# A change to a kernel

A Trainium2 kernel in raw Bass. Each change is traced through the code before it is run; then its result is given, and at the end why.

## The inputs

From the reference program:

~~~python
D_MODEL = 2048
BATCH = 1
SEQ = 256
DEPTH = 1
DA_HEADS = 4
DA_HD = 64
DA_W = DA_HEADS * 2 * DA_HD
SW_HEADS = 8
SW_KV = 2
SW_HD = 64
WINDOW = 128
SW_QW = SW_HEADS * SW_HD
SW_KW = SW_KV * SW_HD
MB_HEADS = 8
MB_HD = 64
MB_W = MB_HEADS * MB_HD
MB_BLOCK = 256
MB_TOPK = 3
MB_CHUNK = 32
Q_BLOCK = 128
N_BUCKETS = 32
MAX_DIST = 128
N_ATT_HEADS = DA_HEADS + SW_HEADS + MB_HEADS
N_BRANCH = 3
IN_W = 3 * DA_W + SW_QW + 2 * SW_KW + 3 * MB_W + N_BRANCH * D_MODEL
D_FF = 5632
CONV_W = 3
EPS = 1e-6
DEPTH_2 = 2
N_MIXERS = 2
GRID_W = 64
N_META = 16
NORM_EPS = 1e-6
ATTN_HEADS = 16
ATTN_KV_HEADS = 8
ATTN_GROUP = ATTN_HEADS // ATTN_KV_HEADS
ATTN_HEAD_DIM = 128
ATTN_WIDTH = ATTN_HEADS * ATTN_HEAD_DIM
ATTN_KV_WIDTH = ATTN_KV_HEADS * ATTN_HEAD_DIM
ATTN_IN = 2 * ATTN_WIDTH + 2 * ATTN_KV_WIDTH
ROPE_THETA = 10000.0
ROPE_AXIS_DIM = ATTN_HEAD_DIM // 2
GLA_HEADS = 4
GLA_KEY_DIM = D_MODEL // 2
GLA_VALUE_DIM = D_MODEL
GLA_HEAD_K = GLA_KEY_DIM // GLA_HEADS
def setup_inputs(seed=0):
    out = dict(first_inputs(seed))
    for name, value in second_inputs(seed + 1).items():
        if name != "x":
            out[name + "_2"] = value
    return out
def setup_inputs(seed=0):
    import zlib
    import numpy as np
    out = dict(_drawn_inputs(seed))
    spreads = {}
    factors = {'sinks': 4.641,
     'post_ffn_g': 3.465,
     'post_norm_2': 3.469,
     'attn_q_norm_2': 8.0,
     'attn_k_norm_2': 8.0,
     'gla_gk_bias_2': 2.671,
     'gla_o_norm_2': 6.124}
    for name, (base, spread) in spreads.items():
        noise = np.random.default_rng([zlib.crc32(name.encode()), seed]).standard_normal(out[name].shape)
        drawn = base * np.exp(spread * noise) if base else spread * noise
        out[name] = __import__('jax').numpy.asarray(drawn.astype(out[name].dtype))
    for name, factor in factors.items():
        out[name] = (out[name] * factor).astype(out[name].dtype)
    return out
~~~

## The kernel

This version passes the check below. Parts that the changes do not touch are left out, as marked.

~~~python
import math
from contextlib import ExitStack
import numpy as np
import concourse.bass as bass
from concourse import mybir
F32 = mybir.dt.float32
F32R = mybir.dt.float32r
ALU = mybir.AluOpType
ACT = mybir.ActivationFunctionType
AX = mybir.AxisListType
P = 128
D = 2048
KD = D // P
TB = 256
TM = 16
T2 = TB + TM
# ... lines 17 to 29 left out
AT_HEADS, AT_KV, AT_HD = 16, 8, 128
# ... lines 31 to 94 left out
def two_blocks_kernel(nc, A, out):
    ctx = ExitStack()
    with ctx:
        place_at = [(nc.sbuf_base + 31) // 32 * 32]
        def sb(name, shape, dt=F32, at_=None):
            size = int(np.prod(shape[1:])) * 4
            off = place_at[0] if at_ is None else at_
            t = nc.alloc_sbuf_tensor_at(name, shape, dt, offset=off)
            if at_ is None:
                place_at[0] = off + (size + 31) // 32 * 32
            return t
# ... lines 106 to 126 left out
        msq_at = place_at[0]
# ... lines 128 to 134 left out
        hm = sb("hm", [P, KD, TM], at_=tmp_at + KD * TM * 4)
        mstat = sb("mstat", [P, 2, TM], at_=tmp_at + 2 * KD * TM * 4)
        xpart = sb("xpart", [P, 2, 3, 4], at_=tmp_at + 3 * T2 * 4)
        xterm = sb("xterm", [P, 2, 3], at_=tmp_at + 3 * T2 * 4 + 96)
        R2 = place_at[0] + (128 - place_at[0]) % 256
        LIMIT = nc.sbuf_usable_end
        def region(*parts, base=None):
            off, made = R2 if base is None else base, []
            for name, shape, dt in parts:
                made.append(sb(name, shape, dt, at_=off))
                off += (int(np.prod(shape[1:])) * 4 + 31) // 32 * 32
            assert off <= LIMIT, (parts[0][0], off, LIMIT)
            return made
        def in_turns(ap):
            return ap.rearrange("p (h c) -> p c h", h=2)
        def halves(ap):
            return ap.rearrange("p (h c) -> p h c", h=2)
        def untwined(ap):
            return ap.rearrange("p (c h) -> p h c", h=2)
        def halves_of(ap):
            return ap.rearrange("p k (h c) -> p k h c", h=2)
        def untwined_of(ap):
            return ap.rearrange("p k (c h) -> p k h c", h=2)
        def parts_in_turns(ap):
            return ap.rearrange("p s (h c) -> p s c h", h=2)
        def parts_together(ap):
            return ap.rearrange("p (s c h) -> p h c s", s=2, h=2)
        def ha(t, k, c0, n):
            return t[:, k * AS + c0:k * AS + c0 + n]
        bias_at = R2 + 4 * (8 * TB * 2 + 4 * QKV + 4 * TB + 2 * TB + 2 * P)
        xn = sb("xn", [P, 2, D], at_=R2)
        mrow, prow, tabx, hots, line, lamv, xsum, xrstd = region(
            ("mrow", [TM, D], F32), ("prow", [P, PAR_GROUPS, P], F32),
            ("tabx", [N_BUCKETS + 1, N_HEADS], F32), ("hots", [N_BUCKETS + 1, 2, LINE], F32),
            ("line", [N_HEADS, 2, LINE], F32), ("lamv", [HD, 6], F32),
            ("xsum", [P, 2], F32), ("xrstd", [P, 2], F32), base=bias_at + N_HEADS * TB * 4)
        (qaT, kaT, vatok, qbT, kbT, vbtok, qcT, kcT, vctok, bias, yhi, ylo, sbias, prob, probT, osb, sinkb, sinkn, nmax, ssum,
         esink) = region(
            ("qaT", [P, 4, TB], F32), ("kaT", [P, 4, TB], F32), ("vatok", [P, 2, QKV], F32),
            ("qbT", [P, 4, TB], F32), ("kbT", [P, 2, TB], F32), ("vbtok", [P, 2, P], F32),
            ("qcT", [P, 4, TB], F32), ("kcT", [P, 4, TB], F32), ("vctok", [P, 2, QKV], F32),
            ("bias", [P, N_HEADS, TB], F32), ("yhi", [P, 12, TB], F32R), ("ylo", [P, 12, TB], F32R),
            ("sbias", [P, 2, 384], F32), ("prob", [P, 4, 384], F32), ("probT", [P, 2, 384], F32),
            ("osb", [P, 4, TB], F32), ("sinkb", [P, SW_HEADS], F32), ("sinkn", [P, SW_HEADS], F32), ("nmax", [P, 24, 2], F32),
            ("ssum", [P, 24, 2], F32), ("esink", [P, 8, 2], F32))
        osq = sb("osq", [P, 4, TB], F32, at_=bias_at)
        ors = sb("ors", [P, 4, TB], F32, at_=bias_at + 4096)
        yn = sb("yn", [P, 4, TB], F32, at_=bias_at + 8192)
        (gate,) = region(("gate", [P, 48, TB], F32))
        assert R2 + 48 * TB * 4 <= bias_at + N_HEADS * TB * 4
        mixtmp = sb("mixtmp", [P, 2, 4, TB], F32, at_=bias_at + N_HEADS * TB * 4 + 24 * TB * 4)
        YN_AT = [None, R2, act_at, R2 + 4 * KD * T2]
        GAIN_AT = [None, R2 + 4 * 2 * D, act_at + 4 * KD * AS, R2 + 4 * (KD * T2 + 2 * D)]
        XN_AT = [R2, R2 + 4 * 3 * D, R2 + 4 * (24 * T2 + 3 * 1024), R2 + 4 * (16 * T2 + 3 * D)]
        yn1, yn3 = (sb(f"yn{b}", [P, 2, D], at_=YN_AT[b]) for b in (1, 3))
        gain1, gain3 = (sb(f"gain{b}", [P, D], at_=GAIN_AT[b]) for b in (1, 3))
        yn2 = sb("yn2", [P, KD, AS], at_=YN_AT[2])
        gain2 = sb("gain2", [P, KD, AS], at_=GAIN_AT[2])
        xnorm = [xn] + [sb(f"xn{b}", [P, 2, D], at_=XN_AT[b]) for b in (1, 2, 3)]
        (yT,) = region(("yT", [P, KD, T2], F32))
        ghi, glo, pr = region(("ghi", [P, FT, TB], F32R), ("glo", [P, FT, TB], F32R), ("pr", [P, 2, TB], F32),
                              base=R2 + 64)
        cv = sb("cv", [P, 4, TB], F32, at_=tmp_at)
        rxdiag, rxrow = msq, rstd
        FIRST_GATED = 4
        qk2, v2, v2m, gs2, cos, sin, turned2, sq2, rs2, n2, nc2, nm2, sum2, vt2, pT3, z2_pad, z2hi_first, z2lo_first = region(
            ("qk2", [P, 24, T2], F32), ("v2", [P, 2, 1024], F32R), ("v2m", [P, 1024], F32R), ("gs2", [P, KD, T2], F32), ("cos", [P, T2], F32),
            ("sin", [P, T2], F32), ("turned2", [P, 2, T2], F32), ("sq2", [P, 2, T2], F32), ("rs2", [P, 2, T2], F32),
            ("n2", [P, 2, T2], F32), ("nc2", [P, 2, T2], F32), ("nm2", [P, AT_HEADS, 3], F32), ("sum2", [P, AT_HEADS, 3], F32), ("vt2", [P, 2, 4, T2], F32),
            ("pT3", [P, 2, T2], F32R), ("z2_pad", [P, 32 + 1216 - 2 * T2], F32), ("z2hi_first", [P, FIRST_GATED, AS], F32R), ("z2lo_first", [P, FIRST_GATED, AS], F32R))
        p2 = sb("p2", [P, 2, 3, T2], F32, at_=R2 + 4 * (24 * T2 + 3 * 1024 + KD * T2))
# ... lines 206 to 212 stand in the diff
                  [sb("v2_low10", [P, 512], F32R, at_=vt2_at + 4 * 512), sb("v2_low11", [P, 512], F32R, at_=vt2_at + 4 * 4 * T2)]]
        (gqk, v3, v3m, gg, maskf, maskb, reset, vt3, qdec, kinv, kendf, kendb, kfar, kback, sc, osq3, scm) = region(
            ("gqk", [P, 16, T2], F32), ("v3", [P, 2, D], F32), ("v3m", [P, D], F32R), ("gg", [P, KD, TB], F32), ("maskf", [P, P], F32),
            ("maskb", [P, P], F32), ("reset", [P, T2], F32), ("vt3", [P, 2, 4, T2], F32), ("qdec", [P, 2, 2, TB], F32),
            ("kinv", [P, 2, 2, TB], F32), ("kendf", [P, 2, T2], F32), ("kendb", [P, 2, TB], F32), ("kfar", [P, 2, 240], F32),
            ("kback", [P, 2, 192], F32), ("sc", [P, 2, TB], F32), ("osq3", [P, 4, TB], F32), ("scm", [P, TB], F32R))
        dec = sb("dec", [P, 2, 2, 4], F32, at_=tmp_at + 2 * T2 * 4)
        gate_at = R2 + 4 * (16 * T2 + 3 * D + KD * TB + 2 * P + T2 + 2 * 4 * T2)
        lrT = sb("lrT", [P, T2], F32R, at_=gate_at)
        up_at = R2 + 4 * (16 * T2 + 3 * D)
        up_w = sb("up_w", [2 * GL_RANK, 2, KT * P], F32, at_=up_at)
        up_parts = sb("up_parts", [P, 2, KT * P], F32R, at_=up_at + 4 * 2 * KT * P)
        zabs = sb("zabs", [P, 2, 4, T2], F32, at_=gate_at + 2 * T2 * 4 + 2 * KT * P * 4)
        z0_at = R2 + 4 * (16 * T2 + 3 * D + KD * TB + 2 * P + T2) + 192
        z0hi = sb("z0hi", [P, 4, TB], F32R, at_=z0_at)
        z0lo = sb("z0lo", [P, 4, TB], F32R, at_=z0_at + 4 * 4 * TB)
        yrow = sb("yrow", [P, 2, D], F32, at_=R2)
        orow = sb("orow", [P, 2, D], F32, at_=R2 + KD * T2 * 4)
        gainrow = sb("gainrow", [P, D], F32, at_=R2 + KD * T2 * 4 + 4 * 2 * D)
        ysum = sb("ysum", [P, 2, 4], F32, at_=tmp_at)
        yroot = sb("yroot", [P, 2], F32, at_=tmp_at + 32)
        bank = ctx.enter_context(nc.psum_tensor("bank", [P, 8, 512], F32))
        def rows_of(w, c0, width, k0, nk):
            return w.rearrange("(k p) n -> p k n", p=P)[:, k0:k0 + nk, bass.ds(c0, width)]
        w_in, w_out, w_up, w_down = A["w_in"][0], A["w_out"][0], A["w_up"][0], A["w_down"][0]
        w_o = [A["w_oa"][0], A["w_ob"][0], A["w_oc"][0]]
        attn_in, attn_out = A["attn_w_in_2"][0], A["attn_w_out_2"][0]
        gla_in, gla_out = A["gla_w_in_2"][0], A["gla_w_out_2"][0]
        lines_dram = nc.dram_tensor("bias_lines", [N_HEADS, LINE + 1], F32, kind="Internal").ap()
        park_dram = nc.dram_tensor("parked_x", [P, 2 * D], F32, kind="Internal").ap()
        def unit_tiles(ph, j):
            if ph == "kvb":
                return 4 * j, 4
            if ph == "oabc":
                return (2 * (j % 2), 2) if j % 8 < 4 else (j % 8 - 4, 1)
            if ph == "down":
                return (2 * (j % 24), 2) if j % 24 < 20 else (20 + j % 24, 1)
            if ph == "up":
                return 4 * (j % 8 // 2), 4
            if ph == "lr":
                return 0, KD
            return 2 * (j % 8), 2
        def chunk_of(ph, j):
            if ph == "kvb":
                return 0, j == 0, j == 3
            if ph == "oabc":
                return 3 * (j // 8) + min(j % 8 // 2, 2), j % 8 in (0, 2, 4), j % 8 in (1, 3, 7)
            if ph == "down":
                return j // 24, j % 24 == 0, j % 24 == 23
            if ph == "lr":
                return 0, True, True
            return j // 8, j % 8 == 0, j % 8 == 7
        def unit_width(u, i, n):
            if isinstance(i, int):
                u += i * n
                for ph in ("oabc", "down", "lr"):
                    if U0[ph] <= u < U0[ph] + TRIPS[ph] * UNITS[ph] and unit_tiles(ph, (u - U0[ph]) % UNITS[ph])[1] != 2:
                        return UNIT // 2
            return UNIT
        def is_rank_unit(u, i, n):
            return isinstance(i, int) and u + i * n == U0["lr"]
        def rank_columns(u, part):
            return whi[:, u % RING, :].rearrange("p (k s n) -> p k s n", k=KD, s=2)[:, :, part, :]
        def rank_rows(u):
            return raw[:, u % RAW, 0:UNIT // 2].rearrange("p (k n) -> p k n", k=KD)
        def unit_source(ph, i, j):
            k0, nk = unit_tiles(ph, j)
            def col(c, per):
                return at(c, i, per)
            if ph in ("qkva", "qkvc"):
                first = 0 if ph == "qkva" else 3 * QKV + QKV + 2 * P
# ... lines 284 to 329 left out
        qk_sq, qk_sum, qk_root, qk_rstd, qk_normed, qk_cos, qk_sin, qk_done = map(
            sem, "qk_sq qk_sum qk_root qk_rstd qk_normed qk_cos qk_sin qk_done".split())
# ... lines 332 to 335 left out
        x_parked, x_back, up_clear, z_sum, z_abs, z_min, z_exp, z_ln, z_sub, cum_ready, v3_turned, v3_taken = map(
            sem, "x_parked x_back up_clear z_sum z_abs z_min z_exp z_ln z_sub cum_ready v3_turned v3_taken".split())
# ... lines 338 to 343 left out
        for name, tiles in (("norm0", KD), ("mix", KD), ("norm1", KD), ("ff", FT), ("norm2", KD), ("z2", AT_HEADS),
# ... lines 345 to 366 left out
        def spare_rows(b, n):
            rows = bank[:, 4 + n, :] if b == 2 else xnorm[3][:, n // 2, 512 * (n % 2):512 * (n % 2) + 512]
            return rows.rearrange("p (k f) -> p k f", f=P)
# ... lines 370 to 410 left out
        def parts_of(s):
            h, second = divmod(s, 2)
            if h >= AT_HEADS:
                return ()
            return ((2,) if h % 2 == 0 else ()) if second else (0, 1)
        def parts_rows(q):
            return (P, P, 2 * TM)[q]
        def probs(h, q):
            return p2[0:parts_rows(q), (h // 2 if q == 2 else h) % 2, q, :]
# ... lines 420 to 435 left out
        def load_parameters(eng, first):
            for name, rows in PARAMS:
# ... lines 438 to 440 left out
                while r < rows:
                    g, p0 = divmod(PAR[name] + r, P)
                    m = min(rows - r, P - p0)
# ... lines 444 to 513 left out
        def _(act):
# ... lines 515 to 598 left out
            def rows_moments(b, c):
                for tt in range(2):
# ... lines 601 to 604 left out
                    for q, rows in ((0, x_rows(tt, 512 * c, 512)), (2, y_rows(b, tt, 512 * c, 512))):
                        act.wait_ge(xs_squared, N_XS[b] + 4 * c + 2 * tt + q // 2)
                        act.activation(spare_rows(b, 0), rows, ACT.Square, accum_out=xpart[:, tt, q, c:c + 1]).then_inc(xs_squared, 1)
# ... lines 608 to 826 left out
            def qk_norm(i, j):
                p, late = divmod(j, 2)
                if not late:
# ... lines 830 to 832 left out
                    act.activation(sq2[:, p % 2:p % 2 + 1, :], qk2[:, bass.ds(i * 4 + (p - 4), 1), :], ACT.Square)\
# ... lines 834 to 840 left out
            qk_out = feature_out(qk2, T2, ACT.Copy)
# ... lines 842 to 850 left out
            def values(s):
                for n, step in enumerate(VALUE_STEPS):
                    if s == step:
# ... lines 854 to 857 left out
                        else:
                            act.wait_ge(up_clear, 1)
                            act.activation(v2m[0:TM, i * 512:(i + 1) * 512], bank[0:TM, 7, :], ACT.Copy)
                            act.activation(v2m[32:32 + TM, i * 512:(i + 1) * 512], bank[0:TM, 7, :], ACT.Copy).then_inc(v2_taken, 1)
            def attend(s):
                h, second = divmod(s, 2)
                for q in parts_of(s):
                    rows = parts_rows(q)
# ... lines 866 to 868 left out
                    act.activation(probs(h, q), bank[0:rows, (4, 5, 4)[q], 0:T2], ACT.Exp,
                                   bias=nm2[0:rows, h, q:q + 1], accum_out=sum2[0:rows, h, q:q + 1]).then_inc(p2_ready, 1)
                if second and 1 <= h <= AT_HEADS:
# ... lines 872 to 882 left out
                    act.wait_ge(up_clear, 1)
# ... lines 884 to 888 left out
            def gated_hi(h):
                act.wait_ge(z2_ready, h + 1)
                act.activation(z2_part(0, h), qk2[:, h, :], ACT.Copy).then_inc(z2hi, 1)
# ... lines 892 to 919 left out
            def beside_gqk(i, j):
# ... lines 921 to 925 left out
                if j == 2:
                    act.wait_ge(up_clear, 2)
# ... lines 928 to 1059 left out
        def _(dve):
# ... lines 1061 to 1120 left out
            def start_step(i, j):
# ... lines 1122 to 1131 left out
                if j == 8:
# ... lines 1133 to 1136 left out
                    dve.tensor_scalar(qkgain[:, 0:AT_HEADS], column("attn_q_norm_2").to_broadcast([P, AT_HEADS]),
                                      AT_HD ** -0.5, None, ALU.mult).then_inc(lam_ready, 1)
                    dve.tensor_scalar(qkgain[:, AT_HEADS:], column("attn_k_norm_2").to_broadcast([P, AT_KV]), 1.0, None,
# ... lines 1140 to 1142 left out
            def rows_gained(b, c, tt):
# ... lines 1144 to 1146 left out
                rows, made, gain = bank[:, row_bank(b, c, tt), :], y_rows(b, tt, 512 * c, 512), gain_rows(b, 512 * c, 512)
                if b == 3:
                    y = dve.tensor_tensor(made, rows.rearrange("p (k f) -> p k f", f=P), gain, ALU.mult)
                else:
                    by_half = "p (h k) f -> p h k f"
                    y = dve.tensor_tensor(made.rearrange(by_half, h=2), rows.rearrange("p (k f h) -> p h k f", h=2, f=P),
# ... lines 1153 to 1488 left out
            def qk_norm(i, j):
# ... lines 1490 to 1500 left out
                dve.scalar_tensor_tensor(n2[:, p % 2:p % 2 + 1, :], qk2[:, bass.ds(i * 4 + (p - 4), 1), :],
                                         qkgain[:, bass.ds(i * 4 + (p - 4), 1)], rs2[:, p % 2:p % 2 + 1, :],
                                         ALU.mult, ALU.mult).then_inc(qk_normed, 1)
            def qk_rotate(p, i):
                head = qk2[:, bass.ds(i * 4 + (p - 4), 1), :]
                dve.wait_ge(qk_turned[p % 2], at(64 * (p // 2 - 1), i, 128))
                dve.tensor_tensor(head, turned2[:, p % 2:p % 2 + 1, :], sin[:, :].rearrange("p (o t) -> p o t", o=1),
                                  ALU.mult).then_inc(qk_sin, 1)
                dve.wait_ge(qk_sin, at(p - 3, i, 4))
                dve.wait_ge(qk_cos, at(p - 3, i, 4))
                dve.tensor_tensor(head, head, nc2[:, p % 2:p % 2 + 1, :], ALU.add).then_inc(qk_done, 1)
            def gated(h):
                dve.wait_ge(acc_free, 4 * C0["ag"] + h + 1)
                dve.wait_ge(o2_taken, h + 1)
                dve.tensor_tensor(qk2[:, h, :], qk2[:, h, :], gs2[:, h, :], ALU.mult).then_inc(z2_ready, 1)
            def attend(s):
                h, second = divmod(s, 2)
                for q in parts_of(s):
                    rows = parts_rows(q)
                    dve.wait_ge(s2_ready, part_number(h, q) + 1)
                    dve.tensor_reduce(nm2[0:rows, h, q:q + 1], bank[0:rows, (4, 5, 4)[q], 0:T2], AX.X, ALU.max, negate=True)\
                       .then_inc(max2_ready, 1)
                if not second and 2 <= h < AT_HEADS + 2:
                    hh = h - 2
                    dve.wait_ge(o2_ready, hh + 1)
                    dve.tensor_copy(halves(qk2[:, hh, :]), untwined(bank[:, 7, 0:T2])).then_inc(o2_taken, 1)
                if second and 1 <= h <= AT_HEADS:
                    hh = h - 1
                    dve.wait_ge(pT2_act, pT2_copies(hh - 1) + 1 if hh else 1)
                    if hh >= 2:
                        dve.wait_ge(o2_ready, hh - 1)
                    dve.tensor_tensor(pT2_low[hh % 2][:, :, 0:TB], bank[:, 6, :].rearrange("p (k t) -> p k t", k=2),
                                      pT2[:, hh % 2, 0:2, 0:TB].bitcast(F32), ALU.subtract).then_inc(pT2_dve, 1)
                if second and h < AT_HEADS:
                    dve.wait_ge(p2_ready, part_number(h + 1, 0))
                    dve.reciprocal(sum2[:, h, 0:2], sum2[:, h, 0:2]).then_inc(inv2, 1)
                    if h % 2 == 0:
                        dve.reciprocal(sum2[0:2 * TM, h, 2:3], sum2[0:2 * TM, h, 2:3]).then_inc(inv2, 1)
                    dve.wait_ge(inv2, meta_turns(h))
                    for q in range(3 if h % 2 == 0 else 2):
                        dve.tensor_scalar(probs(h, q), probs(h, q), sum2[0:parts_rows(q), h, q:q + 1], None,
                                          ALU.mult).then_inc(p2_scaled, 1)
                if second and 1 <= h <= AT_HEADS:
                    hh = h - 1
                    dve.wait_ge(pT2_act, pT2_copies(hh))
                    if hh % 2 == 0:
                        if hh:
                            dve.wait_ge(o2_ready, hh)
                        turned_meta = bank[:, 5, 0:4 * TM].rearrange("p (k h t) -> p k h t", k=2, h=2)
                        for odd in range(2):
                            dve.tensor_tensor(pT2_low[odd][:, :, TB:T2], turned_meta[:, :, odd, :],
                                              pT2[:, odd, 0:2, TB:T2].bitcast(F32), ALU.subtract)
                    dve.tensor_tensor(pT3[32:32 + TM, hh % 2, :], bank[0:TM, 5, 4 * TM:4 * TM + T2],
                                      pT3[0:TM, hh % 2, :].bitcast(F32), ALU.subtract).then_inc(pT_low, 1)
                for n, step in enumerate(VALUE_STEPS):
                    if s != step:
                        continue
                    i, tt = VALUE_TILES[n]
                    dve.wait_ge(v2_taken, n + 1)
                    if tt < 2:
                        dve.tensor_tensor(v2_low[i][tt][:, :], bank[:, 7, :], v2[:, tt, i * 512:(i + 1) * 512].bitcast(F32),
                                          ALU.subtract).then_inc(v_low, 1)
                        continue
                    dve.tensor_tensor(v2m[64:64 + TM, i * 512:(i + 1) * 512], bank[0:TM, 7, :],
                                      v2m[0:TM, i * 512:(i + 1) * 512].bitcast(F32), ALU.subtract).then_inc(v_low, 1)
                if second and s >= 17:
                    gated((s - 17) // 2)
            trip("aqk", 0, after=later_lo(2))
            dve.wait_ge(const_in, 32)
            trip("aqk", 1, after=qk_norm)
            with dve.Fori(2, TRIPS["aqk"]) as i:
                trip("aqk", i, after=qk_norm)
            trip("av", 0, after=lambda i, j: qk_norm(TRIPS["aqk"], j))
            def rotated(i, j):
                if j >= 2:
                    attend(j - 2)
                if j != 1:
# ... lines 1578 to 1584 stand in the diff
            for h in range(11, AT_HEADS):
                gated(h)
            def gated_low(h):
                if h == FIRST_GATED:
                    dve.wait_ge(act_ready, LO["z2"] + FIRST_GATED)
                dve.wait_ge(z2hi, h + 1)
                dve.tensor_tensor(z2_part(1, h), qk2[:, h, :], z2_part(0, h).bitcast(F32), ALU.subtract).then_inc(act_ready, 1)
            def before_aout(i, j):
                if (i, j) == (0, 0):
                    for h in range(FIRST_GATED, 8):
                        gated_low(h)
            def beside_aout(i, j):
                if i == 0 and j < 2:
                    for h in range(8 + 4 * j, 12 + 4 * j):
                        gated_low(h)
                if i and j == 3:
                    for tt in range(2):
                        rows_gained(3, i - 1, tt)
                if i and j == 4:
                    rows_crossed(3, i - 1)
                if i == TRIPS["aout"] - 1 and j == 6:
                    row_coefficients(3)
            for i in range(TRIPS["aout"]):
                trip("aout", i, None, before_aout, beside_aout, held=int(i == TRIPS["aout"] - 1))
            norm(3, "gqk")
            def beside_gqk(i, j):
                if j == 0:
                    meta_sum(1)
                if j == 3:
                    meta_inverse(1)
                    y = yT[:, :, TB:T2]
                    dve.tensor_tensor(y, y, over_meta(mstat[:, 1, :]), ALU.mult).then_inc(m_scaled, 1)
                    dve.wait_ge(m_scaled, 2)
                    dve.tensor_tensor(y, y, over_columns(G_POST_META), ALU.mult).then_inc(m_scaled, 1)
                    dve.wait_ge(m_scaled, 3)
                    dve.tensor_tensor(xm[:, :, :], xm[:, :, :], y, ALU.add).then_inc(m_made, 1)
                if j == 4:
                    meta_sum(2)
                if j == 6:
                    meta_norm(2, 3)
                    meta_lo(2)
            trip("gqk", 0, after=later_lo(3))
            trip("gqk", 1, after=beside_gqk)
            R = 2 * GL_RANK
            def up_low(i, j):
                if (i, j) == (2, 4):
                    dve.wait_ge(up_hi, 1)
                    dve.tensor_tensor(up_parts[R:2 * R, :, :], up_w[:, :, :], up_parts[0:R, :, :].bitcast(F32), ALU.subtract)\
                       .then_inc(up_lo, 1)
            for i in range(2, TRIPS["gqk"]):
                trip("gqk", i, after=up_low)
            def lr_out(i, chunk, u, n):
                dve.wait_ge(up_hi, 2)
                dve.tensor_tensor(halves(lrT[2 * R:3 * R, :]), untwined(bank[0:R, 7, 0:T2]), halves(lrT[0:R, :].bitcast(F32)), ALU.subtract)\
                   .then_inc(acc_free, 4)
            stream("lr", lr_out)
            def log_decay(g, j):
                if g == 0 and j == 0:
                    dve.wait_ge(x_parked, 16)
                    dve.wait_ge(const_in, 112)
                if j == 0:
                    for t in range(4):
                        n = 4 * g + t
                        dve.wait_ge(z_abs, n + 1)
                        dve.tensor_scalar(halves(cum[:, n, :]), untwined(bank[:, 4 + t, 0:T2]), column("gla_gk_bias_2", n), 0.0, ALU.add,
                                          ALU.min).then_inc(z_min, 1)
                if j == 3:
                    dve.wait_ge(z_ln, g + 1)
                    dve.wait_ge(z_min, 4 * g + 4)
                    dve.tensor_tensor(cum[:, 4 * g:4 * g + 4, :], cum[:, 4 * g:4 * g + 4, :], zabs[:, g % 2, :, :], ALU.subtract)\
# ... lines 1655 to 1700 left out
            def blocks(ap, p0, p1, c0, step, width):
                rows = ap[p0:p1, :]
                return bass.AP(tensor=rows.tensor, offset=rows.offset + c0, ap=[list(rows.ap[0]), [step, 2], [1, width]])
# ... lines 1704 to 1795 left out
        def _(pe):
# ... lines 1797 to 2049 left out
                    mm.then_inc(tile_pass, (1, 2)[tt])
            qkv("qkvc")
            for i in range(2):
                for j in range(UNITS["gates"]):
                    features("gates", i, j, model(TB), TB, both=model_parts)
                    beside("gates", i, j)
            with pe.Fori(2, TRIPS["gates"]) as i:
                for j in range(UNITS["gates"]):
                    features("gates", i, j, model(TB), TB, both=model_parts)
            pe.wait_ge(o_free, 12)
            pe.wait_ge(y_done, 1)
            for i in range(TRIPS["oabc"]):
                for j in range(UNITS["oabc"]):
                    branch = chunk_of("oabc", j)[0] % 3
                    features("oabc", i, j, lambda part, k: (yhi, ylo)[part][:, 4 * branch + k, :], TB)
            for i in range(TRIPS["wout"]):
                for j in range(UNITS["wout"]):
                    rows_of_unit("wout", 1, i, j)
                    if (i, j) == (0, 10):
                        meta_mean(0)
            keep_busy(1, 12)
            for g in range(2):
                norm_turn(1, g)
            def spread_rows():
                pe.wait_ge(rx_diag, 2)
                for tt in range(2):
                    mm = pe.matmul(bank[:, 7, tt * P:(tt + 1) * P], ones[:, :], rxdiag[:, tt * P:(tt + 1) * P], start=True, stop=True)
                mm.then_inc(rx_spread, 1)
            for j in range(UNITS["up"]):
                if j == 9:
                    pe.wait_ge(rx_row, 1)
                features("up", 0, j, model(TB), TB, LO["norm1"] if j < 8 else None, both=model_parts)
                if j in (0, 2, 3):
                    g = 2 * j if j > 1 else 2
                    norm_turn(1, g)
                    norm_turn(1, g + 1)
                if j == 7:
                    spread_rows()
            with pe.Fori(1, TRIPS["up"]) as i:
                for j in range(UNITS["up"]):
                    features("up", i, j, model(TB), TB, both=model_parts)
            for i in range(TRIPS["down"]):
                for j in range(UNITS["down"]):
                    rows_of_unit("down", 2, i, j)
            norm(2)
            pe.wait_ge(m_ready, 1)
            def qk_norm(i, j):
                p, odd = divmod(j, 2)
                if odd:
                    return
                pe.wait_ge(qk_sq, at(p - 3, i, 4))
                if not under(p - 4, i, 4, 2):
                    pe.wait_ge(qk_root, at(p - 5, i, 4))
                pe.matmul(bank[:, 4 + p % 2, 0:T2], ones[:, :], sq2[:, p % 2, :], start=True, stop=True).then_inc(qk_sum, 1)
            TOK = ((0, P), (P, P), (TB, TM))
            def turn_values(src, b, tt):
                c0, rows = TOK[tt]
                for t in range(4):
                    mm = pe.transpose(bank[0:rows, b, t * P:(t + 1) * P], src[:, t, c0:c0 + rows], ident[:, :])
                return mm
            def attend(s):
                h, second = divmod(s, 2)
                for q in parts_of(s):
                    c0, rows = TOK[q]
                    if s == 0 and q == 0:
                        pe.wait_ge(qk_done, 24)
                    if q == 0 and h:
                        pe.wait_ge(p2_ready, part_number(h, 0))
                    if q == 1 and h >= 2:
                        pe.wait_ge(pT2_act, pT2_copies(h - 2))
                        pe.wait_ge(pT_low, h - 1)
# ... lines 2121 to 2128 stand in the diff
                    pe.wait_ge(p2_scaled, part_number(hh + 1, 0))
                    if hh:
                        pe.wait_ge(pT2_dve, hh)
                    for kt in range(2):
                        for q in range(2):
                            mm = pe.transpose(bank[:, 6, kt * TB + q * P:kt * TB + (q + 1) * P],
                                              p2[:, hh % 2, q, kt * P:(kt + 1) * P], ident[:, :])
                    mm.then_inc(p2_turned, 1)
                    if h < AT_HEADS:
                        pe.wait_ge(p2_ready, part_number(h, 2))
                    if hh % 2 == 0:
                        for kt in range(2):
                            pe.transpose(bank[:, 5, 2 * kt * TM:2 * (kt + 1) * TM], probs(hh, 2)[:, kt * P:(kt + 1) * P],
                                         ident[0:2 * TM, 0:2 * TM])
                    c0 = 4 * TM + TB - hh % 2 * TM
                    pe.transpose(bank[0:TM, 5, c0:c0 + 2 * TM], probs(hh, 2)[:, TB:T2], ident[0:2 * TM, 0:2 * TM])
                    for q in range(2):
                        mm = pe.transpose(bank[0:TM, 5, 4 * TM + q * P:4 * TM + (q + 1) * P], probs(hh, q)[:, TB:T2], ident[:, :])
                    mm.then_inc(p2_turned, 1)
                if not second and 2 <= h < AT_HEADS + 2:
                    hh = h - 2
                    kv = hh // 2
                    pe.wait_ge(pT2_act, pT2_copies(hh))
                    pe.wait_ge(pT2_dve, hh + 1)
                    pe.wait_ge(pT_low, hh + 1)
                    pe.wait_ge(v2_taken, 3 * (1 + kv // 4))
                    pe.wait_ge(v2_taken, sum(step < s for step in VALUE_STEPS))
                    pe.wait_ge(v_low, sum(step < s for step in VALUE_STEPS))
                    if hh:
                        pe.wait_ge(o2_taken, hh)
                    for kt in range(2):
                        values_of = (v2[:, kt, kv * P:(kv + 1) * P], v2_low[kv // 4][kt][:, kv % 4 * P:(kv % 4 + 1) * P])
                        turned_of = (pT2[:, hh % 2, kt, :], pT2_low[hh % 2][:, kt, :])
                        for vp, tp in PASSES:
                            pe.matmul(bank[:, 7, 0:T2], values_of[vp], in_turns(turned_of[tp]), start=(kt, vp, tp) == (0, 0, 0), stop=False)
                    pe.matmul(bank[:, 7, 0:T2], v2m[0:64 + TM, kv * P:(kv + 1) * P], in_turns(pT3[0:64 + TM, hh % 2, :]),
                              start=False, stop=True).then_inc(o2_ready, 1)
                for n, step in enumerate(VALUE_STEPS):
                    if s == step:
                        i, tt = VALUE_TILES[n]
                        if n % 3 == 0:
                            pe.wait_ge(acc_free, 4 * (C0["av"] + i + 1))
                        if s > 4:
                            pe.wait_ge(o2_taken, (s - 1) // 2 - 1)
                        if n:
                            pe.wait_ge(v2_taken, n)
                            pe.wait_ge(v_low, n)
                        turn_values(vt2[:, i, :, :], 7, tt).then_inc(v2_turned, 1)
            def aqk_trip(i, norms=True):
                for j in range(UNITS["aqk"]):
                    features("aqk", i, j, model(T2), T2, None if norms else LO["norm2"])
                    if norms:
                        qk_norm(i, j)
                    elif j < 6:
                        norm_turn(2, 2 + j)
            aqk_trip(0, norms=False)
            aqk_trip(1)
            with pe.Fori(2, TRIPS["aqk"]) as i:
                aqk_trip(i)
            for i in range(TRIPS["av"]):
                for j in range(UNITS["av"]):
                    features("av", i, j, model(T2), T2)
                    if i == 0:
                        qk_norm(TRIPS["aqk"], j)
                    elif j >= 2:
                        attend(j - 2)
            for i in range(TRIPS["ag"]):
                for j in range(UNITS["ag"]):
                    features("ag", i, j, model(T2), T2)
                    attend(8 * (i + 1) + j - 2)
            def turn_y(c, t):
# ... lines 2200 to 2301 left out
                score(bank[C:P, 5, 3 * C:4 * C], kback, 0, 1, 1)
                for tt in range(2):
                    score(bank[0:C, 5, (4 + tt) * C:(5 + tt) * C], kendf, 2 * tt * C, 0, 2 * tt + 1)
                    mm = score(bank[C:P, 5, (4 + tt) * C:(5 + tt) * C], kendb, (2 * tt + 1) * C, 1, 2 * tt)
                mm.then_inc(x_sum, 1)
            def head_step(h, lag):
                if lag == 0:
                    scores(h)
                if lag == 1:
                    far_scores(h)
                if lag == 3:
                    pe.wait_ge(v3_taken, 3 * TRIPS["gv"])
                    pe.wait_ge(sc_ready, 3 * h + 3)
                    pe.wait_ge(scm_low, h + 1)
                    pe.wait_ge(v_low, 6 + GL_HEADS)
                    for v in range(4):
                        col = h * GL_V + v * P
                        o = bank[:, 6 + v // 2, (v % 2) * TB:(v % 2 + 1) * TB]
                        for k in range(2):
                            pe.matmul(o, v3[:, k, col:col + P], sc[:, k, :], start=k == 0, stop=False)
                        mm = pe.matmul(o, v3m[0:64 + TM, col:col + P], scm[0:64 + TM, :], start=False, stop=True)
                    mm.then_inc(o3_ready, 1)
                if lag == 4:
                    pe.wait_ge(sc_part, 2 * h + 2)
                    pe.wait_ge(o3_added, 2 * h + 2)
                    pe.matmul(bank[:, 4, 0:TB], ones[:, :], osq3[:, 0, :], start=True, stop=True).then_inc(o3_sum, 1)
            for i in range(TRIPS["gg"]):
                for j in range(UNITS["gg"]):
                    features("gg", i, j, model(TB), TB)
                    if (i, j) == (0, 0):
                        for tt in range(3):
                            values(TRIPS["gv"] - 1, tt)
                    for h in range(GL_HEADS):
                        head_step(h, 8 * i + j - HEAD_AT[h])
            def gout_half(i, j, tt):
                u, (_, begins, ends) = U0["gout"] + i * UNITS["gout"] + j, chunk_of("gout", j)
                n = 2 * i + j // 8
                k0, nk = unit_tiles("gout", j)
                w = [t[:, u % RING, :].rearrange("p (k n) -> p k n", k=nk) for t in (whi, wlo)]
                b = 2 * (n % 2) + tt
                if begins and n < 2:
                    pe.wait_ge(acc_free, 4 * (C0["gout"] - 1) + b + 1)
                elif begins:
                    pe.wait_ge(y_gained, 8 + 2 * (n - 2) + tt + 1)
                if n == 0:
                    pe.wait_ge(act_ready, LO["z3"] + j // 2 + 1)
                for k in range(nk):
                    for wp, ap in PASSES:
                        mm = pe.matmul(bank[:, b, :], gated(ap, k0 + k)[:, tt * P:(tt + 1) * P], in_turns(w[wp][:, k, :]),
                                       start=begins and k == 0 and (wp, ap) == (0, 0),
                                       stop=ends and k == nk - 1 and wp == 1)
                mm.then_inc(tile_pass, 2)
            last = UNITS["gout"] - HELD_UNITS
            for i in range(TRIPS["gout"]):
                for j in range(UNITS["gout"]):
                    unit_begin("gout", i, j)
                    gout_half(i, j, 0)
                    if i == 0 or j < last:
                        gout_half(i, j, 1)
            for j in range(last, UNITS["gout"]):
                gout_half(TRIPS["gout"] - 1, j, 1)
        @block.gpsimd
        def _(pool):
            def low(dst, whole, high, done):
                pool.tensor_tensor(dst, whole, high.bitcast(F32), ALU.subtract).then_inc(done, 1)
            pool.wait_ge(ya_hi, 1)
            low(ylo[:, 0:DA_HEADS, :], yn[:, :, :], yhi[:, 0:DA_HEADS, :], y_done)
            with pool.Fori(0, TRIPS["up"]) as i:
                for t in range(4):
                    pool.wait_ge(ff_prod, at(t + 1, i, 4))
                    pool.tensor_copy(ghi[:, bass.ds(i * 4 + t, 1), :], pr[:, t % 2:t % 2 + 1, :]).then_inc(ffhi_ready, 1)
# ... lines 2373 to 2378 stand in the diff
                pool.wait_ge(qk_normed, n + 1)
                if n >= 2:
                    pool.wait_ge(qk_done, n - 1)
                pool.tensor_tensor(nc2[:, n % 2, :], n2[:, n % 2, :], cos[:, :], ALU.mult).then_inc(qk_cos, 1)
            for h in range(FIRST_GATED):
                pool.wait_ge(z2hi, h + 1)
                low(z2_part(1, h), qk2[:, h, :], z2_part(0, h), act_ready)
            pool.wait_ge(y_gained, 8)
            pool.memset(v3m[0:64 + TM, :].bitcast(F32), 0.0)
            pool.memset(scm[0:64 + TM, :].bitcast(F32), 0.0)
            pool.wait_ge(xn_turned, 4 * KD // 2)
            pool.memset(up_w[:, :, :], 0.0).then_inc(up_clear, 1)
            for h in range(GL_HEADS):
                keys = gqk[:, KT + 2 * h:KT + 2 * h + 2, :]
                for d, (t, T) in enumerate(((kendf, T2), (kendb, TB))):
                    pool.wait_ge(e_d, 2 * h + d + 1)
                    pool.tensor_tensor(t[:, :, :], t[:, :, :], keys[:, :, 0:T], ALU.mult).then_inc(k_end, 1)
                for d in range(2):
                    pool.wait_ge(e_k, 2 * h + d + 1)
                    pool.tensor_tensor(kinv[:, d, :, :], kinv[:, d, :, :], keys[:, :, 0:TB], ALU.mult).then_inc(k_inv, 1)
                if h == 1:
                    pool.wait_ge(z3hi, 1)
                    low(z0lo[:, :, :], gg[:, 0:4, :], z0hi[:, :, :], act_ready)
            for h in range(1, GL_HEADS):
                pool.wait_ge(z3hi, h + 1)
                tiles = [t[:, :].rearrange("p (k t) -> p k t", t=AS)[:, 4 * h:4 * h + 4, 0:TB] for t in (alo, ahi)]
                if h == 1:
                    pool.wait_ge(tile_pass, 4 * U0["gout"])
                low(tiles[0], gg[:, 4 * h:4 * h + 4, :], tiles[1], act_ready)
INS = ["x", "rel_bias_table", "w_in", "b_gate", "lam_q1", "lam_k1", "lam_q2", "lam_k2", "diff_subln_g", "sinks", "w_oa",
       "w_ob", "w_oc", "w_out", "pre_mix_g", "post_mix_g", "pre_ffn_g", "post_ffn_g", "w_up", "conv_w", "conv_b", "w_down",
       "meta_tokens_2", "pre_norm_2", "post_norm_2", "attn_w_in_2", "attn_q_norm_2", "attn_k_norm_2", "attn_w_out_2",
       "gla_w_in_2", "gla_gk_up_2", "gla_gk_bias_2", "gla_o_norm_2", "gla_w_out_2"]
def kernel(**inputs):
    import concourse.bacc as bacc
    from concourse.bass_utils import run_bass_kernel_spmd
    nc = bacc.Bacc("TRN2", target_bir_lowering=False, num_devices=1, dynamic_dma_scratch_size=64)
    arrays = {name: np.ascontiguousarray(inputs[name]) for name in INS}
    arrays |= shape_constants()
    access = {name: nc.dram_tensor(f"in_{name}", a.shape, mybir.dt.from_np(a.dtype), kind="ExternalInput").ap()
              for name, a in arrays.items()}
    access["subln"] = access["diff_subln_g"]
    out = nc.dram_tensor("out", (TB, D), F32, kind="ExternalOutput").ap()
    two_blocks_kernel(nc, access, out)
    result = run_bass_kernel_spmd(nc, [{f"in_{name}": a for name, a in arrays.items()}], core_ids=[0])
    return result.results[0]["out"].reshape(1, TB, D)
~~~

## The check

Each version is built for the chip and then run in the instruction-level simulator with its race detector on. The run must end, and the outputs must be finite and agree with the reference within bounds. A version can fail by a data race, a semaphore race, a deadlock, NaN or inf, wrong values, a read of memory that it has not written, or a refusal by the build. The simulator fills memory that was never written with NaN and refuses most reads of bytes that still belong to an earlier tile.

## Change 1, to the kernel above

~~~diff
--- before.py
+++ after.py
@@ -206,7 +206,7 @@
         pT2 = sb("pT2", [P, 2, 2, T2], F32R, at_=R2 + 4 * (24 * T2 + 3 * 1024 + KD * T2 + 6 * T2))
         pT2_low = [sb("pT2_low0", [P, 2, T2], F32R, at_=R2 + 4 * (24 * T2 + 3 * 1024 + KD * T2 + 10 * T2)),
                    sb("pT2_low1", [P, 2, T2], F32R, at_=tmp_at)]
-        qmeta = sb("qmeta", [P, AT_HEADS * TM], F32, at_=msq_at)
+        qmeta = sb("qmeta", [P, AT_HEADS * TM + P - 2 * TM], F32, at_=msq_at)
         vt2_at = R2 + 4 * (24 * T2 + 3 * 1024 + KD * T2 + 12 * T2 + 2 * 3 * AT_HEADS)
         pad_at = vt2_at + 4 * (2 * 4 * T2 + 2 * T2)
         v2_low = [[sb("v2_low00", [P, 512], F32R, at_=pad_at), sb("v2_low01", [P, 512], F32R, at_=vt2_at)],
@@ -1578,7 +1578,7 @@
                     return
                 qk_rotate(3, TRIPS["aqk"])
                 dve.wait_ge(qk_done, 24)
-                dve.tensor_copy(qmeta[:, :].rearrange("p (h t) -> p h t", t=TM), qk2[:, 0:AT_HEADS, TB:T2]).then_inc(qk_done, 1)
+                dve.tensor_copy(qmeta[:, 0:AT_HEADS * TM].rearrange("p (h t) -> p h t", t=TM), qk2[:, 0:AT_HEADS, TB:T2]).then_inc(qk_done, 1)
             trip("av", 1, after=rotated)
             for i in range(TRIPS["ag"]):
                 trip("ag", i, after=lambda i, j: attend(8 * (i + 1) + j - 2))
@@ -2121,8 +2121,9 @@
                     if q == 2:
                         pe.wait_ge(p2_ready, part_number(h, 1))
                         pe.wait_ge(qk_done, 25)
-                    queries = qk2[:, h, c0:c0 + rows] if q < 2 else qmeta[:, h * TM:(h + 2) * TM]
-                    pe.matmul(bank[0:parts_rows(q), (4, 5, 4)[q], 0:T2], queries, qk2[:, AT_HEADS + h // 2, :],
+                        pe.wait_ge(up_clear, 1)
+                    queries = qk2[:, h, c0:c0 + rows] if q < 2 else qmeta[:, h * TM:h * TM + P]
+                    pe.matmul(bank[:, (4, 5, 4)[q], 0:T2], queries, qk2[:, AT_HEADS + h // 2, :],
                               start=True, stop=True).then_inc(s2_ready, 1)
                 if second and 1 <= h <= AT_HEADS:
                     hh = h - 1
@@ -2373,6 +2374,7 @@
                     pool.wait_ge(ffhi_ready, at(t + 1, i, 4))
                     low(glo[:, bass.ds(i * 4 + t, 1), :], pr[:, t % 2:t % 2 + 1, :], ghi[:, bass.ds(i * 4 + t, 1), :], act_ready)
             pool.wait_ge(const_in, 32)
+            pool.memset(qmeta[:, AT_HEADS * TM:], 0.0)
             pool.memset(v2m[0:64 + TM, :].bitcast(F32), 0.0)
             pool.memset(pT3[0:64 + TM, :, :].bitcast(F32), 0.0).then_inc(up_clear, 1)
             for n in range(24):
~~~

### Trace

1. Hunks in order.
- `qmeta` grows from 16·16 = 256 to 256 + 96 = 352 fp32 columns, still at `msq_at`.
- The DVE copy now names `qmeta[:, 0:AT_HEADS * TM]`, the same 256 columns, and still increments `qk_done`.
- In PE `attend`, part q == 2 gains `pe.wait_ge(up_clear, 1)`. Its stationary slice goes from 32 to 128 columns, and the output is now `bank[:, ...]` for every q.
- Pool gains `pool.memset(qmeta[:, AT_HEADS * TM:], 0.0)` after `const_in` 32, ahead of the `v2m` and `pT3` memsets.

2. Indices. `parts_of` yields part 2 for even h only, so h = 0, 2, ..., 14. h = 0 reads columns 0:128; h = 8 reads 128:256; h = 10 reads 160:288; h = 14 reads 224:352. The last equals the width, so nothing is out of bounds. Columns 0:256 come from DVE under `qk_done` 25, and 256:352 from Pool.

3. Values. Column m of the stationary operand becomes output row m. Rows 0:32 still come from columns h·16 to h·16+32, the two heads' meta queries. Rows 32:128 hold other heads' products or zeros. Readers use `bank[0:rows, ...]` with rows = 32 in the DVE maximum and in the ACT Exp, so the extra rows are never consumed. For q < 2, `parts_rows(q)` was already 128, so those matmuls are unchanged.

4. Can rows 32:128 of bank 4 collide? Part (h,0) already writes all 128 rows of bank 4, and its readers are the maximum and the Exp. Before part 2, PE waits `p2_ready` at `part_number(h, 1)`, which for h = 0 is 1, the Exp of (0,0). That Exp takes `nm2` as its bias, which the DVE maximum makes; the ACT wait between them is left out. The next writer, (h+1,0), waits `part_number(h + 1, 0)`, which counts part 2's Exp: 3 for h = 0. The transposes go to banks 5 and 6, and values and outputs to bank 7. The earlier `qk_norm` use of banks 4 and 5 ends before `qk_done` 24. No new overlap appears.

5. Does `up_clear` 1 cover the new memset, although the increment hangs on the third memset, over 80 partitions? The Trainium skill's GPSIMD page says consecutive Pool instructions are no barrier between cores, but each core takes its own share in order, and completion needs all eight cores, idle ones sending a dummy request. Cores 5 to 7 therefore answer for `pT3` only after their share of `qmeta`. The increment implies that all 128 partitions of the memset are done.

6. Can the wait hang? Pool reaches the memsets after the `up` loop and `const_in` 32. DVE needs that same `const_in` 32 before `trip("aqk", 1...)`, well before attention. Nothing there needs PE's part 2. The second `up_clear` increment follows `y_gained` 8, after attention, and does not disturb a wait for 1.

7. Whose bytes are 1024 to 1408 past `msq_at`? The definitions of `msq`, `rstd` and `tmp_at` are left out. `rxdiag, rxrow = msq, rstd` is printed, and `rxdiag` is used over 256 columns, so `msq` has at least 1024 bytes. If `rstd` comes next, the pad lies in its early columns, possibly with the tail of `msq`.

8. Is `rstd` live when Pool writes? Its printed role is the spread row scale of norm 1: PE waits `rx_row` at `up` j == 9. Pool passes every `ff_prod` of the `up` loop first, so products made from that scale are finished. `spread_rows` is called nowhere else in the printed PE code. Norm 2 turns rows through `xnorm` and `norm_turn(2, ...)`, the meta tokens use `mstat`, and the head norms use `sq2` and `rs2`. No printed line uses `msq` or `rstd` between the memset and the last part 2. This could fail only through a hidden use, for example in norm 2.

9. Legality. fp32 operands on both sides, 128 stationary columns, 272 moving columns within one 2 KiB bank, and a Pool memset in SBUF are all allowed. The `qmeta` slice starts at multiples of 64 bytes. It is placed by explicit address, so `place_at` does not move and no space sum changes.

10. Weighing. Bounds, values, banks and waits hold. The riskiest new access is the memset over the bytes after `msq`: its read is closed by `pe.wait_ge(up_clear, 1)`, and its write against norm 1's scale by the `ff_prod` waits. What remains is an unseen user of those bytes, which could show as a data race. The forecast is a pass.

Verdict before the run: it passes the check (chance of passing: 77 in 100).

### Result

The version passed the check. It also gave the right result on a Trainium2 chip.

## Why change 1 passed

A near version read memory that it had not written, or went out of bounds:

~~~text
RuntimeError: Attempt to read data for sbuf tensor qmeta_142 (id: 99) accessed memory that's potentially conflicting with
  - rstd_62 (line 102, 
~~~

From that version to this one:

~~~diff
--- before.py
+++ after.py
@@ -2122,4 +2122,5 @@
                         pe.wait_ge(p2_ready, part_number(h, 1))
                         pe.wait_ge(qk_done, 25)
+                        pe.wait_ge(up_clear, 1)
                     queries = qk2[:, h, c0:c0 + rows] if q < 2 else qmeta[:, h * TM:h * TM + P]
                     pe.matmul(bank[:, (4, 5, 4)[q], 0:T2], queries, qk2[:, AT_HEADS + h // 2, :],
@@ -2374,4 +2375,5 @@
                     low(glo[:, bass.ds(i * 4 + t, 1), :], pr[:, t % 2:t % 2 + 1, :], ghi[:, bass.ds(i * 4 + t, 1), :], act_ready)
             pool.wait_ge(const_in, 32)
+            pool.memset(qmeta[:, AT_HEADS * TM:], 0.0)
             pool.memset(v2m[0:64 + TM, :].bitcast(F32), 0.0)
             pool.memset(pT3[0:64 + TM, :, :].bitcast(F32), 0.0).then_inc(up_clear, 1)
~~~

The riskiest place is the 96 new columns of `qmeta`. The DVE copy fills only `qmeta[:, 0:AT_HEADS * TM]`, columns 0:256, while the PE slice `qmeta[:, h * TM:h * TM + P]` passes column 256 for h = 10 (160:288), h = 12 (192:320) and h = 14 (224:352).

`pool.memset(qmeta[:, AT_HEADS * TM:], 0.0)` writes 256:352 under the name `qmeta`, and `pe.wait_ge(up_clear, 1)` orders the matmul after it. The increment hangs on the later `pT3` memset. By the GPSIMD page each core takes its shares in turn and completion needs all eight cores, so `up_clear` 1 also covers the `qmeta` memset.

The near version lacks exactly these two lines. Its message names a read of `qmeta_142` conflicting with `rstd_62`: some of the pad bytes still belonged to `rstd`, and the check refuses such a read. That h = 10 is the first read refused is likely, since the message does not print the column.

The extra products land in bank 4 rows 32:128, which no printed reader takes: the maximum and the Exp use `bank[0:rows, ...]` with 32 rows. So stale finite bytes there would likely have left the numbers unchanged; the near version on a chip is not run.

The trace in hindsight. The forecast was right. Steps 2 and 5 decided it: step 2 splits the columns into 0:256 from DVE and 256:352 from Pool, and step 5 ties the `qmeta` memset to the increment on `pT3`.

The numbers recount: 256 + 96 = 352, 14·16 + 128 = 352, five cores for 80 partitions. Step 7 guessed that `rstd` follows `msq`; the near message confirms that `rstd` holds bytes that `qmeta` covers. Step 8 rested on left-out lines for the uses of `rstd`, the `ff_prod` increments and what `const_in` 32 follows; step 4 on the unseen `part_number` and ACT wait. The pass settles for the simulator that no unseen user of those bytes races with the memset; the chip run gave the right result.

To carry over. When a matmul operand is widened over padding that overlays an older buffer, check that the padding is written under the new name before the first slice that reaches it, and that the reader waits on a semaphore covering that write.
